# A change to a kernel

A Trainium2 kernel in raw Bass. Each change is traced through the code before it is run; then its result is given, and at the end why.

## The inputs

From the reference program:

~~~python
D_MODEL = 1024
BATCH = 1
SEQ = 512
DEPTH = 1
HEAD_DIM = 64
N_ATTN_HEADS = 8
N_KV_GROUPS = 2
HEADS_PER_GROUP = N_ATTN_HEADS // N_KV_GROUPS
ATTN_WIDTH = N_ATTN_HEADS * HEAD_DIM
CONV_WIDTH = D_MODEL - ATTN_WIDTH
KV_WIDTH = N_KV_GROUPS * HEAD_DIM
N_BRANCH = 3
CMP_BLOCK = 32
CMP_STRIDE = 16
CMP_HIDDEN = 4 * HEAD_DIM
SEL_BLOCK = 64
SEL_TOPK = 16
WINDOW = 512
Q_BLOCK = 128
CONV_K = 3
D_FF = 4 * D_MODEL
IN_WIDTH = ATTN_WIDTH + 6 * KV_WIDTH + N_BRANCH * N_ATTN_HEADS + 3 * CONV_WIDTH
EPS = 1e-6
NEG = -1e30
FORCE_BONUS = 1e4
CHUNK = 64
N_MOD = 6
M_HEADS = 4
M_QK_DIM = 128
M_V_DIM = 256
M_QK_WIDTH = M_HEADS * M_QK_DIM
M_V_WIDTH = M_HEADS * M_V_DIM
CONV_WIDTH_2 = 4
A_HEADS = 8
Q_LORA = 384
KV_LORA = 256
QK_NOPE = 128
QK_ROPE = 64
V_HEAD = 128
A_V_WIDTH = A_HEADS * V_HEAD
ROPE_THETA = 10000.0
N_BRANCHES = 2
IN_SIZES = (M_QK_WIDTH, M_QK_WIDTH, M_V_WIDTH, M_V_WIDTH, M_HEADS, M_HEADS,
            Q_LORA, KV_LORA, QK_ROPE, N_BRANCHES * D_MODEL)
def setup_inputs(seed=0):
    out = dict(first_inputs(seed))
    for name, value in second_inputs(seed + 1).items():
        if name != "x":
            out[name + "_2"] = value
    return out
def setup_inputs(seed=0):
    import zlib
    import numpy as np
    out = dict(_drawn_inputs(seed))
    spreads = {}
    factors = {'g_q': 7.37,
     'g_k': 8.0,
     'b_cmp1': 8.0,
     'b_cmp2': 7.417,
     'g_out': 3.832,
     'g_ffn_norm': 3.667,
     'mod_b_2': 4.92,
     'norm1_g_2': 8.0,
     'conv_w_2': 2.841,
     'conv_b_2': 200.0,
     'igate_b_2': 200.0,
     'fgate_b_2': 7.639,
     'q_norm_g_2': 8.0,
     'kv_norm_g_2': 8.0,
     'w_uq_2': 4.741,
     'norm2_g_2': 7.352,
     'b_group_2': 7.872,
     'b_router_2': 26.764,
     'final_norm_g_2': 21.048}
    for name, (base, spread) in spreads.items():
        noise = np.random.default_rng([zlib.crc32(name.encode()), seed]).standard_normal(out[name].shape)
        drawn = base * np.exp(spread * noise) if base else spread * noise
        out[name] = __import__('jax').numpy.asarray(drawn.astype(out[name].dtype))
    for name, factor in factors.items():
        out[name] = (out[name] * factor).astype(out[name].dtype)
    return out
~~~

## The kernel

This version passes the check below. Parts that the changes do not touch are left out, as marked.

~~~python
from contextlib import ExitStack
import concourse.bass as bass
import numpy as np
from concourse import mybir
F32 = mybir.dt.float32
F32R = mybir.dt.float32r
I32 = mybir.dt.int32
ALU = mybir.AluOpType
ACT = mybir.ActivationFunctionType
AX = mybir.AxisListType
P = 128
T = 512
D = 1024
NT = T // P
KT = D // P
PC = 256
PIECE = KT * PC
# ... lines 18 to 29 left out
def ffn_pieces():
    return [(n, r, j) for r in range(FQ) for n in ("up", "down") for j in range(4)]
MOD_PIECES = 24
MH = 4
MV = 256
AH = 8
NE = 32
# ... lines 37 to 45 stand in the diff
    return ([("qk", j) for j in range(4)] + [("om", j) for j in range(4)] + [("vm", j) for j in range(4)]
            + [("c3", j) for j in range(3)]
            + [(n, j) for j in range(4) for n in ("gm", "bm")]
            + [("qn", 0), ("qn", 1), ("qr",), ("va",), ("kn",)]
            + [(n, j) for j in range(4) for n in ("ga", "ba")]
            + [("wout", j) for j in range(4)])
# ... lines 52 to 60 left out
def columns(fields):
    at, out = 0, {}
    for name, n in fields:
        out[name] = (at, at + n)
        at += n
    out["_"] = (0, at)
    return out
PAR = columns([("g_mix", 8), ("g_ffn", 8), ("g_out", 8), ("g_q", 1), ("g_k", 3), ("b_cmp1", 4), ("pe", 32),
# ... lines 69 to 74 stand in the diff
CON = columns([("ident", P), ("tri", P), ("one", 1), ("mhalf", 1)])
BIAS = columns([("alibi", NH * T), ("cmpb", NT * NH * 32), ("cmpm", NT * 32)])
def plan_groups():
# ... lines 78 to 143 left out
GRING = 3
# ... lines 145 to 175 left out
def build(nc, x, wp, par_d, con_d, smw_d, bias_d, par2_d, smw2_d, tab2_d, tab3_d, wexp, out):
    with ExitStack() as ctx:
        def sb(name, n, dt=F32):
            return ctx.enter_context(nc.sbuf_tensor(name, [P, n], dt))
        sems = {}
        def S(name):
            if name not in sems:
                sems[name] = ctx.enter_context(nc.semaphore(name))
            return sems[name]
        X = sb("X", NT * D)
        raw = sb("raw", 2 * PIECE)
        par = sb("par", PAR["_"][1])
        con = sb("con", CON["_"][1])
        smh, sml = sb("smh", SMW2["_"][1], F32R), sb("sml", SMW2["_"][1], F32R)
        st = sb("st", 384)
        arena = sb("arena", 18560)
        with ExitStack() as dense:
            def part(name, n, dt=F32R):
                return dense.enter_context(nc.sbuf_tensor(name, [P, n], dt))
# ... lines 195 to 202 stand in the diff
        Xv = X[:, :].rearrange("p (t n) -> p t n", t=NT)
        def AR(a, n):
            return arena[:, a:a + n]
        def cols(t, table, name):
            a, b = table[name]
            return t[:, a:b]
        ident = cols(con, CON, "ident")
        one = cols(con, CON, "one")
# ... lines 211 to 235 left out
        SP = AR(16512, 1024).rearrange("p (r n) -> p r n", r=2)
# ... lines 237 to 311 left out
        va = Xv
        Ch, Cl = Yhv, Ylv
        tga = AR(16384, 1024).rearrange("p (r n) -> p r n", r=2)
        tba = AR(15360, 1024).rearrange("p (r n) -> p r n", r=2)
        g1row = AR(4096, 1024)
        wtmp = AR(5120, 1024).rearrange("p (r n) -> p r n", r=2)
# ... lines 318 to 329 stand in the diff
            return AR(at[0] - n, n)
        def v3(n):
            return AT(NT * n).rearrange("p (t n) -> p t n", t=NT)
        Lg, gsh, gex, okey = v3(36), v3(4), v3(4), v3(4)
        oh_g, insh, key8, oh1, oh2, d2 = v3(4), v3(8), v3(8), v3(8), v3(8), v3(8)
        gmx, gsum, pg, km, m1, m2, e2, w1c, w2c = (AT(NT) for _ in range(9))
        slots = AT(8)
        ing4 = AT(NT * 32)
        A1, A2, Aa, Sl, Tmp = v3(32), v3(32), v3(32), v3(32), v3(32)
        cntc, nbc, pend = AT(1), AT(1), AT(1)
# ... lines 340 to 360 stand in the diff
        G = [ctx.enter_context(nc.psum_tensor(f"G{i}", [P, 512], F32)) for i in range(GRING)]
        SA = [ctx.enter_context(nc.psum_tensor(f"SA{i}", [P, 512], F32)) for i in range(2)]
        PB = [ctx.enter_context(nc.psum_tensor(f"PB{i}", [P, 512], F32)) for i in range(2)]
# ... lines 364 to 366 left out
        def wait_group(eng, what, i):
            eng.wait_ge(S("group_filled"), GIDX[what, i] + 1)
            return G[GIDX[what, i] % GRING]
        def free_group(ins, what, i):
            ins.then_inc(S("bank_freed_" + GROUPS[GIDX[what, i]][2]), 1)
        def wait_freed(eng, what, i):
            e, n = freed_count(GIDX[what, i])
            eng.wait_ge(S("bank_freed_" + e), n)
# ... lines 375 to 385 left out
        def wait_raw(eng, p):
            slot, loaded, count = raw_slot(p)
            eng.wait_ge(loaded, 16 * count)
# ... lines 389 to 391 left out
        aunits = [(q, h) for q in range(NT) for h in range(AH)]
        M0, A0 = len(units), len(units) + len(munits)
        MSCALE = 0.25 * 128 ** -0.5
        ASCALE = 192 ** -0.5
# ... lines 396 to 408 stand in the diff
            sp.dma_start(par[:, :], par_d).then_inc(S("par_loaded"), 16)
            sp.dma_start(smw, smw_d).then_inc(S("smw_loaded"), 16)
# ... lines 411 to 417 stand in the diff
                        wait_group(sp, "wo", 0)
                    if p[1] >= 2:
# ... lines 420 to 431 stand in the diff
                    sp.wait_ge(S("rows_normed"), 3 * NT)
                    sp.dma_start(x_spill, X[:, :]).then_inc(S("x_spilled"), 16)
                if p == ("vm", 0):
# ... lines 435 to 445 left out
                if p == ("wout", 0):
                    sp.wait_ge(S("values_summed"), A0 + len(aunits))
                    sp.dma_start(X[:, :], x_spill).then_inc(S("x_back"), 16)
                if n == 1:
# ... lines 450 to 471 stand in the diff
            sp.wait_ge(S("stored"), 16 * NT)
        @block.gpsimd
        def _(pool):
            c = [0]
            def own(ins):
                c[0] += 1
                ins.then_inc(S("pool_step"), 1)
                pool.wait_ge(S("pool_step"), c[0])
            def low(p):
                s = SPL[p]
                pool.wait_ge(S("high_split"), s + 1)
                pool.tensor_tensor(wl[:, split_slot(s)], wait_raw(pool, p), wh[:, split_slot(s)].bitcast(F32),
                                   ALU.subtract).then_inc(S("low_split"), 1)
# ... lines 485 to 491 left out
            rstd_of(rstd, ms, ss, NT, D).then_inc(S("rstd_x"), 1)
            pool.wait_ge(S("smh_done"), 1)
            pool.tensor_tensor(sml[:, 0:SMW["_"][1]], smw, smh[:, 0:SMW["_"][1]].bitcast(F32), ALU.subtract).then_inc(S("sml_done"), 1)
# ... lines 495 to 499 left out
            for j in range(2):
# ... lines 501 to 503 left out
                pool.tensor_tensor(rq, mq, mhalf.unsqueeze(2).to_broadcast([P, NT, 4]), ALU.pow).then_inc(S("rstd_q"), 1)
# ... lines 505 to 508 left out
            pool.tensor_tensor(rsk[0:32, :], msk[0:32, :], mhalf[0:32, :].to_broadcast([32, 2]), ALU.pow).then_inc(S("rstd_kc"), 1)
# ... lines 510 to 519 left out
            rstd_of(rstd, ms, ss, NT, D).then_inc(S("rstd_x"), 1)
# ... lines 521 to 525 left out
            rstd_of(rstd2, ms2, ss2, NT, D).then_inc(S("rstd_x"), 1)
            pool.wait_ge(S("smh_done"), 2)
            pool.tensor_tensor(sml[:, :], smw2, smh[:, :].bitcast(F32), ALU.subtract).then_inc(S("sml_done"), 1)
# ... lines 529 to 535 left out
            pool.tensor_tensor(rsc, msc, mhalf.to_broadcast([P, 8]), ALU.pow).then_inc(S("rstd_c"), 1)
            for p in sp_list[NC3 + 1:]:
                low(p)
            pool.wait_ge(S("ss_x"), 4)
# ... lines 540 to 564 stand in the diff
                        .then_inc(S(f"picked{t}"), 16)
            for t in range(NT):
                pool.wait_ge(S("ss_f"), t + 1)
                own(pool.tensor_scalar(msf[:, t:t + 1], ssf[:, t:t + 1], 1.0 / D, EPS, ALU.mult, ALU.add))
                pool.tensor_tensor(rsf[:, t:t + 1], msf[:, t:t + 1], mhalf, ALU.pow).then_inc(S("rstd_f"), 1)
        @block.scalar
        def _(act):
            c = [0]
            def own(ins):
                c[0] += 1
                ins.then_inc(S("act_step"), 1)
                act.wait_ge(S("act_step"), c[0])
            sp_list = split_pieces()
            def high(s):
# ... lines 579 to 582 left out
                act.activation(wh[:, split_slot(s)], wait_raw(act, sp_list[s]), ACT.Copy).then_inc(S("high_split"), 1)
# ... lines 584 to 591 left out
            def norm_rows(n, dst, factor):
                act.wait_ge(S("rstd_x"), n + 1)
                for t in (1, 2):
                    act.activation(dst[:, t, :], Xv[:, t, :], ACT.Copy, scale=factor[:, t:t + 1]).then_inc(S("rows_normed"), 1)
            def transposed_high(what, n, dst, scale):
                for f in range(n):
                    b = wait_group(act, what, f)
                    act.activation(dst[:, f, :], b[:, :], ACT.Copy, scale=scale[:, f:f + 1]).then_inc(S(what + "_high"), 1)
            squares(0, hraw, ss, None)
            act.wait_ge(S("par_loaded"), 16)
            act.activation(cond_t, cols(par, PAR, "c"), ACT.Tanh, scale=0.5).then_inc(S("cond_tanh"), 1)
            norm_rows(0, hraw, rstd)
            act.wait_ge(S("smw_loaded"), 16)
            act.activation(smh[:, 0:SMW["_"][1]], smw, ACT.Copy).then_inc(S("smh_done"), 1)
# ... lines 606 to 780 left out
            for f in range(5):
                b = wait_group(act, "cT2", f)
                act.activation(Ch[:, f, :], b[:, :], ACT.Copy, scale=cols(par, PAR2, "g_cq")[:, f:f + 1] if f < 3 else cols(par, PAR2, "g_ckv")[:, f - 3:f - 2]).then_inc(S("cT2_high"), 1)
# ... lines 784 to 801 left out
            def aunit(u):
                q, h = aunits[u]
                nk = (q + 1) * P
                act.wait_ge(S("score_biased"), A0 + u + 1)
                act.activation(SP3[:, u % 2, 0:nk], SP3[:, u % 2, 0:nk], ACT.Exp, scale=-1.0, bias=nmax2[:, u % 2:u % 2 + 1],
                               accum_out=rsum2[:, (q % 2) * 8 + h:(q % 2) * 8 + h + 1]).then_inc(S("probs_ready"), 1)
            for t in range(len(aunits) + 4):
                if t < len(aunits):
                    aunit(t)
                if t >= 11 and (t - 11) % 8 == 0:
                    q = (t - 11) // 8
                    for i in range(2):
                        b = wait_group(act, "yaT", 2 * q + i)
                        act.activation(Yhv[:, 4 * i:4 * i + 4, q * P:(q + 1) * P], b[:, :].rearrange("p (f n) -> p f n", f=4), ACT.Copy).then_inc(S("yaT_high"), 1)
            for j in range(4):
                high(s)
                s += 1
                for f in range(2):
                    i = 2 * j + f
                    b = wait_group(act, "ga", i)
# ... lines 822 to 826 left out
            for f in range(KT):
                act.wait_ge(S("merged_done"), f + 1)
                act.activation(Hhv[:, f, :], merged[:, f, :], ACT.Copy).then_inc(S("merged_high"), 1)
# ... lines 830 to 836 left out
            for i in range(2):
                b = wait_group(act, "g2r", i)
                r = slice(BS * i, BS * i + BS)
                free_group(act.activation(g2row[r, :], b[r, :], ACT.Copy, scale=0.5), "g2r", i)
            norm_rows(3, hraw3, rstd2)
            for f in range(KT):
                b = wait_group(act, "h3", f)
                act.activation(Hhv[:, f, :], b[:, :], ACT.Identity, scale=aff2[:, f:f + 1], bias=modv[:, 3, f:f + 1]).then_inc(S("h3_high"), 1)
            act.wait_ge(S("group_shifted"), 1)
# ... lines 846 to 861 stand in the diff
                        act.sem_inc(S(f"y_stored{u}"), 32)
            for t in range(NT):
                act.wait_ge(S("x_final"), t + 1)
                act.activation(r12[:, t, 0, :], Xv[:, t, :], ACT.Square, accum_out=ssf[:, t:t + 1]).then_inc(S("ss_f"), 1)
        @block.vector
        def _(dve):
            c = [0]
            def own(ins):
                c[0] += 1
                ins.then_inc(S("dve_step"), 1)
                dve.wait_ge(S("dve_step"), c[0])
# ... lines 873 to 880 left out
            def norm_rows(n, dst, factor):
                dve.wait_ge(S("rstd_x"), n + 1)
                for t in (0, 3):
                    dve.tensor_scalar(dst[:, t, :], Xv[:, t, :], factor[:, t:t + 1], None, ALU.mult).then_inc(S("rows_normed"), 1)
# ... lines 885 to 903 left out
            dve.tensor_reduce(ssqk[:, 0:16].rearrange("p (c o) -> p c o", o=1), AR(14464, 1024).rearrange("p (c d) -> p c d", d=HD), AX.X, ALU.add).then_inc(S("ss_k"), 1)
            dve.wait_ge(S("ss_k"), 1)
            pe = cols(par, PAR, "pe").rearrange("p (c b a) -> p c b a", c=2, b=2)
            for c4 in range(4):
                b = wait_group(dve, "cT", c4)
                for half in range(2):
                    r = slice(64 * half, 64 * half + 64)
                    for a in range(2):
                        src = b[r, 16 * a:16 * a + 496].rearrange("p (i s) -> p s i", s=16)[:, half:16:2, :]
# ... lines 913 to 940 left out
            for i in range(4):
                b = wait_group(dve, "cmp1", i)
                half = cpre[:, (i // 2) * 256:(i // 2 + 1) * 256]
# ... lines 944 to 1347 left out
            for j in range(4):
                for tp in range(2):
                    i = 2 * j + tp
                    b = wait_group(dve, "wout", i)
# ... lines 1352 to 1355 left out
                    free_group(dve.tensor_tensor(xs, xs, w, ALU.add), "wout", i)
            square_last(hraw3, ss2, "wout", 7)
            norm_rows(3, hraw3, rstd2)
            dve.wait_ge(S("tab3_loaded"), 16)
            ftmp3 = xgT.rearrange("p u k n -> p u (k n)")
            for f in range(KT):
                b = wait_group(dve, "h3", f)
                dve.wait_ge(S("h3_high"), f + 1)
                own(dve.tensor_scalar(ftmp3[:, f % 2, :], b[:, :], aff2[:, f:f + 1], modv[:, 3, f:f + 1], ALU.mult, ALU.add))
                free_group(dve.tensor_tensor(Hlv[:, f, :], ftmp3[:, f % 2, :], Hhv[:, f, :].bitcast(F32), ALU.subtract), "h3", f)
# ... lines 1366 to 1373 left out
            wait_freed(dve, "h3", KT - 1)
            b = wait_group(dve, "gr", 0)
            free_group(dve.tensor_copy(gr_rows, b[0:36, :]), "gr", 0)
# ... lines 1377 to 1381 left out
            dve.tensor_tensor(gsh, Lg[:, :, 0:4], bc(gmx, 4), ALU.subtract).then_inc(S("group_shifted"), 1)
# ... lines 1383 to 1391 left out
            dve.tensor_reduce(m2.unsqueeze(2), d2, AX.X, ALU.max).then_inc(S("second_ready"), 1)
# ... lines 1393 to 1406 left out
            own(dve.tensor_tensor(w1c, pg, gsum, ALU.mult))
            own(dve.tensor_tensor(w2c, w1c, e2, ALU.mult))
            b = wait_group(dve, "cnt", 0)
# ... lines 1410 to 1429 stand in the diff
                own(dve.tensor_reduce(slots[:, 4 * k:4 * k + 4].unsqueeze(2), Tmp, AX.X, ALU.add))
            own(dve.tensor_copy(dst_i[:, :], slots))
            own(dve.tensor_scalar(dst_ri[:, :], dst_i[:, :], BS - 1, None, ALU.bitwise_and))
            own(dve.tensor_copy(dst_r, dst_ri[:, :]))
            own(dve.tensor_tensor(dst_b, slots, dst_r, ALU.subtract))
            iota_b = cols(tab3, TAB3, "iota_b").unsqueeze(1).to_broadcast([P, 8, NBLK + 2])
            own(dve.tensor_tensor(block_tok, iota_b, dst_b.unsqueeze(2).to_broadcast([P, 8, NBLK + 2]), ALU.is_equal))
            own(dve.tensor_tensor(block_tok, block_tok, cols(tab3, TAB3, "tok").unsqueeze(2).to_broadcast([P, 8, NBLK + 2]), ALU.mult))
# ... lines 1438 to 1470 stand in the diff
                dve.scalar_tensor_tensor(Xv[:, t, :], r12[:, t, 1, :], w2c[:, t:t + 1], Xv[:, t, :], ALU.mult, ALU.add).then_inc(S("x_final"), 1)
                if t:
                    final(t - 1)
            final(NT - 1)
        @block.tensor
        def _(pe):
# ... lines 1477 to 1485 left out
            def filled(ins):
                ins.then_inc(S("group_filled"), 1)
# ... lines 1488 to 1496 left out
            def rows(what, p, act=None, kts=range(KT), names=None, ready=None):
                h, l = act or (Hhv, Hlv)
                a, b = (w.rearrange("p (k n) -> p k n", n=PC) for w in weights(p))
                for tp in range(2):
                    bank = group(what, names[tp] if names else tp)
                    for j in range(2):
                        t = 2 * tp + j
                        for k in kts:
                            if ready is not None and tp == j == 0:
                                pe.wait_ge(S("ffn_sq"), ready + k + 1)
# ... lines 1507 to 1809 left out
            for i in range(8):
                t, half = divmod(i, 2)
# ... lines 1812 to 1823 left out
            def ascores(u):
# ... lines 1825 to 1829 left out
                pe.matmul(SA[u % 2][:, 0:nk], qrT[r, h // 2, q * P:(q + 1) * P], krT[r, 0:nk], start=False, stop=True).then_inc(S("scores_ready"), 1)
            def aturned(u):
                q, h = aunits[u]
                pe.wait_ge(S("probs_ready"), M0 + u + 1)
                pe.wait_ge(S("pt_copied"), A0 + u - 1)
# ... lines 1835 to 1837 left out
            def avalues(u):
                q, h = aunits[u]
                pe.wait_ge(S("pt_copied"), A0 + u + 1)
# ... lines 1841 to 1886 left out
            for t in range(NT):
                for k in range(t + 1):
                    ins = pe.matmul(bank[:, 32 * t:32 * t + 32], tri if k == t else one.to_broadcast([P, P]), Aa[:, k, :], start=k == 0, stop=k == t)
            filled(ins)
            pe.wait_ge(S("nb_ready"), 1)
            bank = group("pstart", 0)
            pe.matmul(bank[:, 0:32], nbc[0:32, :].to_broadcast([32, P]), triex[0:32, :], start=True, stop=True)
# ... lines 1894 to 1945 stand in the diff
def _col(v):
    return v.reshape(-1, P).T
# ... lines 1948 to 1951 left out
def _piece(inp, p):
    k, c = p[0], PC
    w, w2 = inp["w_in"][0], inp["w_in_2"][0]
    first = {"kcvc": 512, "ksvs": 768, "kwvw": 1024}
# ... lines 1956 to 2019 left out
def kernel(**inputs):
# ... lines 2021 to 2026 left out
    tab3 = np.concatenate([_rows(np.arange(32, 0, -1)), _rows(np.arange(NBLK)), _rows(BS * np.arange(8) + 1),
# ... lines 2028 to 2039 left out
    arrays, args = {}, []
    for name, a in laid.items():
        a = np.ascontiguousarray(a)
        arrays[f"in_{name}_dram"] = a
        args.append(nc.dram_tensor(f"in_{name}_dram", a.shape, mybir.dt.from_np(a.dtype), kind="ExternalInput").ap())
# ... lines 2045 to 2048 left out
~~~

## The check

Each version is built for the chip and then run in the instruction-level simulator with its race detector on. The run must end, and the outputs must be finite and agree with the reference within bounds. A version can fail by a data race, a semaphore race, a deadlock, NaN or inf, wrong values, a read of memory that it has not written, or a refusal by the build. The simulator fills memory that was never written with NaN and refuses most reads of bytes that still belong to an earlier tile. The race detector takes semaphore waits and drains, with what follows from them, as order. Queue order serves between TensorE's matmuls and transposes, except in the row-tile case below; on another engine it does not order a compute instruction's write after an earlier compute instruction's read, whatever the distance. It also counts as data races, when nothing orders them, two engines on one PSUM bank and 32-partition quadrant, reads included; two matmuls from different row tiles of one tiling mode into one bank and quadrant; and two Pool instructions in which different Q7 cores both read or both write the same 16 partitions, the cores being counted from each operand's start partition. A wait on an engine's compute instruction covers its earlier compute instructions. Most reads of SBUF or PSUM bytes last written under another tensor's name are refused, padding included.

## Change 1, to the kernel above

~~~diff
--- before.py
+++ after.py
@@ -37,9 +37,11 @@
 NEG_ = 4
 EG = NE // NEG_
 BS = 64
-NBLK = 48
-MIN_BLK = 2 * T // BS
+OVER = 16
+NBLK = NE + OVER
+AHEAD = 4
 WE = 3 * PIECE
+NSLOT = 6
 WS = 4
 CQ, CKV = 384, 256
 def mixer_pieces():
@@ -69,6 +71,7 @@
                ("conv_w", 12), ("w_cmp2", 256), ("b_cmp2", 128), ("c", 8), ("mod_b", 48)])
 PAR2 = columns([("g_1", 8), ("g_2", 8), ("conv_w2", 32), ("conv_b2", 8), ("g_cq", 3), ("g_ckv", 2), ("b_if", 8), ("b_gr", 36)])
 TAB3 = columns([("dec", 32), ("iota", NBLK), ("thr", 8), ("tok", 2 * NT), ("iota_r", BS), ("iota_b", NBLK + 2), ("final_g", D)])
+TAB3_N = TAB3["final_g"][0]
 SMW = columns([("gl", KT * 24)])
 SMW2 = columns([("if", KT * 8), ("gr", KT * 36)])
 TAB2 = columns([("cos", NT * 32), ("sin", NT * 32), ("causal", T), ("chunk", T)])
@@ -195,8 +198,9 @@
             wh, wl = part("wh", 2 * PIECE), part("wl", 2 * PIECE)
             Hh, Hl = part("Hh", KT * T), part("Hl", KT * T)
             Yh, Yl = part("Yh", KT * T), part("Yl", KT * T)
-        wgu2, wgu3, wdn2, wdn3 = sb("wgu2", 2 * PIECE), sb("wgu3", 2 * PIECE), sb("wdn2", PIECE), sb("wdn3", PIECE)
-        yb_ = sb("yb", D)
+        gu_w = [sb(f"gu_w{i}", 2 * PIECE) for i in range(2)]
+        dn_h, gu_h, dn_l = sb("dn_h", PIECE), sb("gu_h", 2 * PIECE), sb("dn_l", PIECE)
+        gu_y, dn_y = sb("gu_y", 2 * PIECE), [sb(f"dn_y{i}", PIECE) for i in range(2)]
         smw = arena[:, 0:SMW["_"][1]]
         smw2 = arena[:, 0:SMW2["_"][1]]
         x_spill = nc.dram_tensor("x_spill", (P, NT * D), F32).ap()
@@ -318,12 +322,14 @@
         xn_rows = nc.dram_tensor("xn_rows", (T, D), F32).ap()
         y_rows = nc.dram_tensor("y_rows", (NBLK * BS, D), F32).ap()
         hraw3 = AR(0, 4096).rearrange("p (t n) -> p t n", t=NT)
-        wgu = [AR(0, 2 * PIECE), AR(2 * PIECE, 2 * PIECE), wgu2[:, :], wgu3[:, :]]
-        wdn = [AR(4 * PIECE, PIECE), AR(5 * PIECE, PIECE), wdn2[:, :], wdn3[:, :]]
+        wgu = [AR(3 * PIECE, 2 * PIECE), gu_y[:, :], gu_w[0][:, :], gu_w[1][:, :], AR(PIECE, 2 * PIECE), gu_h[:, :]]
+        wdn = [AR(5 * PIECE, PIECE), dn_y[0][:, :], dn_y[1][:, :], AR(0, PIECE), dn_h[:, :], dn_l[:, :]]
         xgT = AR(12288, 1024).rearrange("p (u k n) -> p u k n", u=2, k=KT)
         g2row = AR(13312, 512)
-        tab3 = AR(14336, TAB3["_"][1])
-        at = [14336 + TAB3["_"][1]]
+        yb = AR(13824, D).rearrange("p (u n) -> p u n", u=2)
+        tab3 = AR(14848, TAB3_N)
+        at = [14848 + TAB3_N]
+        final_g = gu_w[0][:, 0:D]
         def AT(n):
             at[0] += n
             assert at[0] <= 18560
@@ -340,21 +346,21 @@
         nb8 = AT(8)
         triex = AT(32)
         ps64 = AT(32)
-        cmpe = AT(NBLK)
-        bexpf = AT(NBLK)
+        own64 = AT(32)
+        cmpe = AT(OVER)
+        bexpf = AT(OVER)
         dst_r, dst_b = AT(8), AT(8)
         dst_ri = AT(8).bitcast(I32)
         place = AR(12288, 8 * BS).rearrange("p (c n) -> p c n", c=8)
         block_tok = AR(12288 + 8 * BS, 8 * (NBLK + 2)).rearrange("p (c n) -> p c n", c=8)
-        bexp_i = AT(NBLK).bitcast(I32)
-        slot_i = AT(NBLK + 2).bitcast(I32)
+        bexp_i = AT(OVER).bitcast(I32)
+        slot_i = AT(NBLK + AHEAD).bitcast(I32)
         dst_i = AT(8).bitcast(I32)
         idxc = AT(WS).bitcast(I32)
         nblkf = AT(1)
         nblk_i = AT(1).bitcast(I32)
-        tanhg = AT(2 * 128).rearrange("p (u n) -> p u n", u=2)
-        acth = AT(2 * 128).rearrange("p (u n) -> p u n", u=2)
-        yb = yb_[:, :].rearrange("p (u n) -> p u n", u=2)
+        actf = AT(2 * P).rearrange("p (u n) -> p u n", u=2)
+        tanhg, acth = (raw[BS:P, n:n + 512].rearrange("p (u n) -> p u n", u=2) for n in (0, 512))
         xg = raw[:, :].rearrange("p (u n) -> p u n", u=WS)
         r12 = AR(0, 8192).rearrange("p (t k n) -> p t k n", t=NT, k=2)
         ssf, msf, rsf = AT(NT), AT(NT), AT(NT)
@@ -396,13 +402,24 @@
         def bc4(a):
             return a.unsqueeze(3).to_broadcast([P, NT, NEG_, EG])
         XT = [G[0], G[1]]
-        GB, UB = [G[2], SA[0]], [SA[1], PB[0]]
+        GU, AB = [G[2], SA[0]], [SA[1], PB[0]]
         YB = [PB[1], OB]
+        def xg_count(b):
+            return 16 * (b // AHEAD) + 16
+        def slot_count(b):
+            return 16 * (b // NSLOT) + 16
+        def over_slot(v):
+            s = (NE + WS + v) % NSLOT
+            return s, 16 * len(range(s, NE, NSLOT))
         def SPsq(f):
             return AR(10368 + 512 * f, 512) if f < 3 else PTs[:, 0, :]
         block = ctx.enter_context(nc.Block())
         @block.sync
         def _(sp):
+            def expert_gu(b):
+                sp.dma_start(wgu[b % NSLOT], wexp[b, :, 0:2 * PIECE]).then_inc(S(f"gu_loaded{b % NSLOT}"), 16)
+            def expert_dn(b):
+                sp.dma_start(wdn[b % NSLOT], wexp[b, :, 2 * PIECE:WE]).then_inc(S(f"down_loaded{b % NSLOT}"), 16)
             for t in range(NT):
                 sp.dma_start(Xv[:, t:t + 1, :], x.rearrange("(t p) n -> p t n", p=P)[:, t:t + 1, :]).then_inc(S(f"x_loaded{t}"), 16)
             sp.dma_start(con[:, :], con_d).then_inc(S("con_loaded"), 16)
@@ -411,7 +428,7 @@
             for n, p in enumerate(ORDER):
                 if p == ("bg", 0):
                     sp.wait_ge(S("bias_loaded"), 16)
-                    for k in range(MIN_BLK * BS, NBLK * BS, T):
+                    for k in range(NE * BS, NBLK * BS, T):
                         sp.dma_start(y_rows[k:k + T, :].rearrange("(t p) n -> p t n", p=P), AR(0, 4096).rearrange("p (t n) -> p t n", t=NT)).then_inc(S("rows_filled"), 16)
                 if p[0] == "mod":
                     if p[1] == 0:
@@ -420,12 +437,17 @@
                         sp.wait_ge(S("mod_summed"), p[1] - 1)
                 elif SPL[p] >= 2:
                     sp.wait_ge(S("low_split"), SPL[p] - 1)
+                if p == ("ga", 2):
+                    sp.wait_ge(S("scores_ready"), A0 + len(aunits))
+                    sp.wait_ge(S("score_biased"), A0 + len(aunits))
+                    expert_gu(0)
+                    expert_dn(0)
                 slot, loaded, _ = raw_slot(p)
                 sp.dma_start(slot, wp[n]).then_inc(loaded, 16)
                 if p == ("qk", 0):
                     wait_freed(sp, "mod", MOD_PIECES - 1)
                     wait_group(sp, "down", 0)
-                    sp.wait_ge(S("rows_filled"), 16 * (NBLK - MIN_BLK) * BS // T)
+                    sp.wait_ge(S("rows_filled"), 16 * OVER * BS // T)
                     sp.dma_start(par[:, 0:PAR2["_"][1]], par2_d).then_inc(S("par2_loaded"), 16)
                     sp.dma_start(smw2, smw2_d).then_inc(S("smw2_loaded"), 16)
                 if p == ("om", 0):
@@ -450,22 +472,44 @@
                     sp.wait_ge(S("sml_done"), 1)
                     sp.dma_start(AR(0, BIAS["_"][1]), bias_d).then_inc(S("bias_loaded"), 16)
             wait_freed(sp, "ba", 7)
-            sp.dma_start(tab3, tab3_d).then_inc(S("tab3_loaded"), 16)
+            sp.dma_start(tab3, tab3_d[:, 0:TAB3_N]).then_inc(S("tab3_loaded"), 16)
+            expert_gu(1)
+            expert_dn(1)
+            expert_dn(2)
+            wait_group(sp, "wout", 7)
+            expert_gu(2)
+            expert_gu(3)
             sp.wait_ge(S("rows_normed"), 4 * NT)
             sp.dma_start(xn_rows.rearrange("(t p) n -> p t n", p=P), hraw3).then_inc(S("xn_stored"), 16)
             sp.wait_ge(S("xn_stored"), 16)
+            wait_group(sp, "h3", KT - 1)
+            wait_freed(sp, "wout", 7)
+            expert_gu(4)
+            expert_dn(3)
+            wait_group(sp, "gr", 0)
+            expert_dn(4)
+            expert_gu(5)
+            expert_dn(5)
+            for b in range(NE - NSLOT):
+                sp.wait_ge(S("up_ready"), b + 1)
+                expert_gu(b + NSLOT)
+                sp.wait_ge(S("y_ready"), b + 1)
+                expert_dn(b + NSLOT)
             sp.wait_ge(S("bexp_ready"), 1)
-            blocks = sp.value_load(nblk_i[0:1, :], min_val=0, max_val=NBLK)
-            with sp.Fori(0, NBLK // WS) as i:
+            blocks = sp.value_load(nblk_i[0:1, :], min_val=0, max_val=OVER)
+            with sp.Fori(0, OVER // WS) as i:
                 for v in range(WS):
                     with sp.If(WS * i + v < blocks):
                         e = sp.value_load(bexp_i[0:1, bass.ds(WS * i + v, 1)], min_val=0, max_val=NE - 1)
-                        sp.wait_ge(S("up_ready"), WS * i + v + 1)
-                        sp.dma_start(wgu[v].rearrange("p (o n) -> p o n", o=1),
-                                     wexp[bass.ds(e, 1), :, 0:2 * PIECE].rearrange("o p n -> p o n")).then_inc(S(f"gu_loaded{v}"), 16)
-                        sp.wait_ge(S("y_ready"), WS * i + v + 1)
-                        sp.dma_start(wdn[v].rearrange("p (o n) -> p o n", o=1),
-                                     wexp[bass.ds(e, 1), :, 2 * PIECE:WE].rearrange("o p n -> p o n")).then_inc(S(f"down_loaded{v}"), 16)
+                        s, _ = over_slot(v)
+                        sp.wait_ge(S("up_ready"), NE - WS + WS * i + v + 1)
+                        sp.dma_start(wgu[s].rearrange("p (o n) -> p o n", o=1),
+                                     wexp[bass.ds(e, 1), :, 0:2 * PIECE].rearrange("o p n -> p o n")).then_inc(S(f"gu_loaded{s}"), 16)
+                        sp.wait_ge(S("y_ready"), NE - WS + WS * i + v + 1)
+                        sp.dma_start(wdn[s].rearrange("p (o n) -> p o n", o=1),
+                                     wexp[bass.ds(e, 1), :, 2 * PIECE:WE].rearrange("o p n -> p o n")).then_inc(S(f"down_loaded{s}"), 16)
+            sp.wait_ge(S("y_ready"), NE)
+            sp.dma_start(final_g, tab3_d[:, TAB3_N:TAB3_N + D]).then_inc(S("final_g_loaded"), 16)
             for t in range(NT):
                 sp.wait_ge(S("out_ready"), t + 1)
                 sp.dma_start(out[t * P:(t + 1) * P, :], Xv[:, t, :]).then_inc(S("stored"), 16)
@@ -540,25 +584,26 @@
             pool.wait_ge(S("ss_last"), 4)
             rstd_of(rstd2, ms2, ss2, NT, D).then_inc(S("rstd_x"), 1)
             pool.wait_ge(S("slot_idx_ready"), 1)
+            pool.wait_ge(S("xn_stored"), 16)
+            for b in range(NE + AHEAD):
+                if b >= AHEAD:
+                    pool.wait_ge(S("xt_ready"), b - AHEAD + 1)
+                pool.indirect_dma_start(xg[0:BS, b % AHEAD, :], None, xn_rows, bass.IndirectOffsetOnAxis(ap=slot_i[0:BS, b:b + 1], axis=0))\
+                    .then_inc(S(f"xg_loaded{b % AHEAD}"), 16)
             pool.wait_ge(S("bexp_ready"), 1)
-            pool.wait_ge(S("xn_stored"), 16)
-            blocks = pool.value_load(nblk_i[0:1, :], min_val=0, max_val=NBLK)
-            def gather(b, u, turn):
-                if turn is not None:
-                    pool.wait_ge(S("xt_ready"), turn)
-                pool.tensor_copy(idxc[0:BS, u:u + 1], slot_i[0:BS, bass.ds(b, 1)]).then_inc(S("idx_ready"), 1)
-                pool.wait_ge(S("idx_ready"), b + 1)
-                pool.sem_inc(S("gather_turn"), 1)
-                pool.indirect_dma_start(xg[0:BS, u, :], None, xn_rows, bass.IndirectOffsetOnAxis(ap=idxc[0:BS, u:u + 1], axis=0))                    .then_inc(S(f"xg_loaded{u}"), 16)
-            gather(0, 0, None)
-            gather(1, 1, None)
-            with pool.Fori(0, NBLK // WS) as i:
+            blocks = pool.value_load(nblk_i[0:1, :], min_val=0, max_val=OVER)
+            with pool.Fori(0, OVER // WS) as i:
                 for v in range(WS):
                     with pool.If(WS * i + v < blocks):
-                        b, u = WS * i + v, v % 2
-                        gather(b + 2, (v + 2) % WS, b + 3)
+                        b = NE + WS * i + v
+                        pool.wait_ge(S("xt_ready"), b + 1)
+                        pool.tensor_copy(idxc[0:BS, v:v + 1], slot_i[0:BS, bass.ds(b + AHEAD, 1)]).then_inc(S("idx_ready"), 1)
+                        pool.wait_ge(S("idx_ready"), WS * i + v + 1)
+                        pool.sem_inc(S("gather_turn"), 1)
+                        pool.indirect_dma_start(xg[0:BS, v, :], None, xn_rows, bass.IndirectOffsetOnAxis(ap=idxc[0:BS, v:v + 1], axis=0))\
+                            .then_inc(S(f"xg_loaded{v}"), 16)
             for u in range(2):
-                pool.wait_ge(S(f"y_stored{u}"), 32 * (NBLK // 2) + 32)
+                pool.wait_ge(S(f"y_stored{u}"), 32 * (NBLK // 2))
             for t in range(NT):
                 for k in range(2):
                     pool.indirect_dma_start(r12[:, t, k, :], None, y_rows, bass.IndirectOffsetOnAxis(ap=dst_i[:, 4 * k + t:4 * k + t + 1], axis=0))\
@@ -846,16 +891,40 @@
             act.activation(gex, gsh, ACT.Exp).then_inc(S("group_exp"), 1)
             act.wait_ge(S("second_ready"), 1)
             act.activation(e2, m2, ACT.Exp).then_inc(S("second_exp"), 1)
+            def turned_copy(b):
+                act.wait_ge(S("act_turned"), b + 1)
+                if b >= 2:
+                    act.wait_ge(S("y_ready"), b - 1)
+                act.activation(actf[:, b % 2, :], AB[b % 2][:, 0:2 * BS], ACT.Copy).then_inc(S("act_copied"), 1)
+            def store(b):
+                act.wait_ge(S("y_copied"), b + 1)
+                for half in range(2):
+                    act.dma_start(y_rows[b * BS:(b + 1) * BS, half * 512:(half + 1) * 512], yb[BS * half:BS * half + BS, b % 2, :]).then_inc(S(f"y_stored{b % 2}"), 16)
+            for b in range(NE):
+                if b >= 1:
+                    turned_copy(b - 1)
+                act.wait_ge(S("up_ready"), b + 1)
+                if b >= 2:
+                    act.wait_ge(S("tanh_free"), b - 1)
+                act.activation(tanhg[:, b % 2, :], GU[b % 2][0:BS, 0:256], ACT.Tanh, scale=0.5).then_inc(S("tanh_ready"), 1)
+                if b >= 2:
+                    store(b - 2)
+            turned_copy(NE - 1)
+            for b in (NE - 2, NE - 1):
+                store(b)
             act.wait_ge(S("bexp_ready"), 1)
-            blocks = act.value_load(nblk_i[0:1, :], min_val=0, max_val=NBLK)
-            with act.Fori(0, NBLK // WS) as i:
+            blocks = act.value_load(nblk_i[0:1, :], min_val=0, max_val=OVER)
+            with act.Fori(0, OVER // WS) as i:
                 for v in range(WS):
-                    b, u = WS * i + v, v % 2
-                    with act.If(b < blocks):
-                        act.wait_ge(S("gate_ready"), b + 1)
-                        act.wait_ge(S("tanh_free"), b + 3)
-                        act.activation(tanhg[:, u, :], GB[u][:, 0:128], ACT.Tanh, scale=0.5).then_inc(S("tanh_ready"), 1)
-                        act.wait_ge(S("y_copied"), b + 5)
+                    b, u = NE + WS * i + v, v % 2
+                    with act.If(WS * i + v < blocks):
+                        act.wait_ge(S("up_ready"), b + 1)
+                        act.wait_ge(S("tanh_free"), b - 1)
+                        act.activation(tanhg[:, u, :], GU[u][0:BS, 0:256], ACT.Tanh, scale=0.5).then_inc(S("tanh_ready"), 1)
+                        act.wait_ge(S("act_turned"), b + 1)
+                        act.wait_ge(S("y_ready"), b - 1)
+                        act.activation(actf[:, u, :], AB[u][:, 0:2 * BS], ACT.Copy).then_inc(S("act_copied"), 1)
+                        act.wait_ge(S("y_copied"), b + 1)
                         for half in range(2):
                             act.dma_start(y_rows[bass.ds(b * BS, BS), half * 512:(half + 1) * 512], yb[BS * half:BS * half + BS, u, :]).then_inc(S(f"y_stored{u}"), 16)
                     with act.Else():
@@ -1410,20 +1479,24 @@
             free_group(dve.tensor_copy(cntc[0:32, :], b[0:32, 0:1]), "cnt", 0)
             wait_freed(dve, "cnt", 0)
             own(dve.tensor_scalar(nb8[0:32, :], cols(tab3, TAB3, "thr")[0:32, :], cntc[0:32, :], None, ALU.is_le))
-            dve.tensor_reduce(nbc[0:32, :], nb8[0:32, :], AX.X, ALU.add).then_inc(S("nb_ready"), 1)
+            dve.tensor_reduce(nbc[0:32, :], nb8[0:32, 1:8], AX.X, ALU.add).then_inc(S("nb_ready"), 1)
             b = wait_group(dve, "rank", 0)
             free_group(dve.tensor_tensor(Sl, b[:, 0:128].rearrange("p (t n) -> p t n", t=NT), Aa, ALU.subtract), "rank", 0)
             b = wait_group(dve, "pstart", 0)
-            own(dve.tensor_scalar(ps64, b[:, 0:32], float(BS), None, ALU.mult))
+            own(dve.tensor_scalar(ps64, b[:, 0:32], float(BS), float((NE - 1) * BS), ALU.mult, ALU.add))
             own(dve.tensor_copy(nblkf, b[:, 33:34]))
             free_group(dve.tensor_copy(pend[0:32, :], b[0:32, 32:33]), "pstart", 0)
             wait_freed(dve, "pstart", 0)
-            dve.tensor_scalar(cmpe[0:32, :], cols(tab3, TAB3, "iota")[0:32, :], pend[0:32, :], None, ALU.is_ge).then_inc(S("ended_ready"), 1)
+            dve.tensor_scalar(cmpe[0:32, :], cols(tab3, TAB3, "iota")[0:32, 0:OVER], pend[0:32, :], None, ALU.is_ge).then_inc(S("ended_ready"), 1)
             b = wait_group(dve, "bexp", 0)
-            free_group(dve.tensor_scalar(bexpf, b[:, 0:NBLK], float(NE - 1), None, ALU.min), "bexp", 0)
+            free_group(dve.tensor_scalar(bexpf, b[:, 0:OVER], float(NE - 1), None, ALU.min), "bexp", 0)
             wait_freed(dve, "bexp", 0)
             own(dve.tensor_copy(nblk_i, nblkf))
             dve.tensor_copy(bexp_i[:, :], bexpf).then_inc(S("bexp_ready"), 1)
+            own(dve.tensor_tensor(own64, cols(tab3, TAB3, "iota_b")[:, 0:NE], ps64, ALU.subtract))
+            own(dve.tensor_scalar(Tmp, Sl, float(BS), None, ALU.is_lt))
+            own(dve.tensor_tensor(Tmp, Tmp, own64.unsqueeze(1).to_broadcast([P, NT, 32]), ALU.mult))
+            own(dve.tensor_tensor(Sl, Sl, Tmp, ALU.add))
             own(dve.tensor_tensor(Sl, Sl, ps64.unsqueeze(1).to_broadcast([P, NT, 32]), ALU.add))
             for A, k in ((A1, 0), (A2, 1)):
                 own(dve.tensor_tensor(Tmp, A, Sl, ALU.mult))
@@ -1438,33 +1511,51 @@
             dve.tensor_tensor(place, cols(tab3, TAB3, "iota_r").unsqueeze(1).to_broadcast([P, 8, BS]),
                               dst_r.unsqueeze(2).to_broadcast([P, 8, BS]), ALU.is_equal).then_inc(S("places_ready"), 1)
             b = wait_group(dve, "slots", 0)
-            dve.tensor_copy(slot_i[0:BS, :], b[0:BS, 0:NBLK + 2]).then_inc(S("slot_idx_ready"), 1)
+            own(dve.memset(slot_i[0:BS, NBLK + 2:NBLK + AHEAD].bitcast(F32), 0.0))
+            dve.tensor_copy(slot_i[0:BS, 0:NBLK + 2], b[0:BS, 0:NBLK + 2]).then_inc(S("slot_idx_ready"), 1)
             a2b = aff2.unsqueeze(2).to_broadcast([P, KT, BS])
             s2b = modv[:, 3, :].unsqueeze(2).to_broadcast([P, KT, BS])
             def scale_shift(b, u):
-                dve.wait_ge(S("xt_ready"), b + 5)
+                dve.wait_ge(S("xt_ready"), b + 1)
                 dve.tensor_tensor(xgT[:, u, :, :], XT[u][:, :].rearrange("p (k n) -> p k n", k=KT), a2b, ALU.mult).then_inc(S("xt_scaled"), 1)
                 dve.wait_ge(S("xt_scaled"), b + 1)
                 dve.tensor_tensor(xgT[:, u, :, :], xgT[:, u, :, :], s2b, ALU.add).then_inc(S("xgT_ready"), 1)
-            blocks = dve.value_load(nblk_i[0:1, :], min_val=0, max_val=NBLK)
-            scale_shift(0, 0)
-            with dve.Fori(0, NBLK // WS) as i:
+            def gated(b, u):
+                dve.wait_ge(S("tanh_ready"), b + 1)
+                dve.scalar_tensor_tensor(acth[:, u, :], tanhg[:, u, :], 1.0, GU[u][0:BS, 0:256], ALU.add, ALU.mult).then_inc(S("tanh_free"), 1)
+                dve.wait_ge(S("tanh_free"), b + 1)
+                dve.tensor_tensor(acth[:, u, :], acth[:, u, :], GU[u][BS:2 * BS, 0:256], ALU.mult).then_inc(S("act_whole"), 1)
+            def row_out(b):
+                dve.wait_ge(S("y_ready"), b + 1)
+                if b >= 2:
+                    dve.wait_ge(S(f"y_stored{b % 2}"), 32 * (b // 2))
+                dve.tensor_tensor(yb[:, b % 2, :], YB[b % 2][:, :], g2row, ALU.mult).then_inc(S("y_copied"), 1)
+            for b in range(2):
+                scale_shift(b, b)
+            for b in range(NE):
+                if b >= 2:
+                    dve.wait_ge(S("act_turned"), b - 1)
+                gated(b, b % 2)
+                scale_shift(b + 2, b % 2)
+                if b >= 1:
+                    row_out(b - 1)
+            row_out(NE - 1)
+            dve.wait_ge(S("bexp_ready"), 1)
+            blocks = dve.value_load(nblk_i[0:1, :], min_val=0, max_val=OVER)
+            with dve.Fori(0, OVER // WS) as i:
                 for v in range(WS):
-                    b, u = WS * i + v, v % 2
-                    with dve.If(b < blocks):
-                        dve.wait_ge(S("tanh_ready"), b + 1)
-                        dve.wait_ge(S("y_ready"), b + 3)
-                        dve.scalar_tensor_tensor(acth[:, u, :], tanhg[:, u, :], 1.0, GB[u][:, 0:128], ALU.add, ALU.mult).then_inc(S("tanh_free"), 1)
-                        dve.wait_ge(S("tanh_free"), b + 5)
-                        dve.wait_ge(S("up_ready"), b + 5)
-                        dve.tensor_tensor(acth[:, u, :], acth[:, u, :], UB[u][:, 0:128], ALU.mult).then_inc(S("act_whole"), 1)
-                        scale_shift(b + 1, 1 - u)
-                        dve.wait_ge(S("y_ready"), b + 5)
-                        dve.wait_ge(S(f"y_stored{u}"), 64 * i + 32 * (v // 2) + 32)
+                    b, u = NE + WS * i + v, v % 2
+                    with dve.If(WS * i + v < blocks):
+                        dve.wait_ge(S("act_turned"), b - 1)
+                        gated(b, u)
+                        scale_shift(b + 2, u)
+                        dve.wait_ge(S("y_ready"), b + 1)
+                        dve.wait_ge(S(f"y_stored{u}"), 32 * (NE // 2) + 64 * i + 32 * (v // 2))
                         dve.tensor_tensor(yb[:, u, :], YB[u][:, :], g2row, ALU.mult).then_inc(S("y_copied"), 1)
+            dve.wait_ge(S("final_g_loaded"), 16)
             def final(t):
                 dve.wait_ge(S("rstd_f"), t + 1)
-                dve.scalar_tensor_tensor(Xv[:, t, :], Xv[:, t, :], rsf[:, t:t + 1], cols(tab3, TAB3, "final_g"), ALU.mult, ALU.mult).then_inc(S("out_ready"), 1)
+                dve.scalar_tensor_tensor(Xv[:, t, :], Xv[:, t, :], rsf[:, t:t + 1], final_g, ALU.mult, ALU.mult).then_inc(S("out_ready"), 1)
             for t in range(NT):
                 dve.wait_ge(S(f"picked{t}"), 32)
                 own(dve.scalar_tensor_tensor(Xv[:, t, :], r12[:, t, 0, :], w1c[:, t:t + 1], Xv[:, t, :], ALU.mult, ALU.add))
@@ -1894,52 +1985,90 @@
             pe.matmul(bank[0:32, 32:33], tri[0:32, 0:32], nbc[0:32, :], start=True, stop=True)
             ins = pe.matmul(bank[:, 33:34], one[0:32, :].to_broadcast([32, P]), nbc[0:32, :], start=True, stop=True)
             filled(ins)
-            pe.sem_inc(S("up_ready"), 1)
             pe.wait_ge(S("ended_ready"), 1)
             bank = group("bexp", 0)
-            filled(pe.matmul(bank[:, 0:NBLK], one[0:32, :].to_broadcast([32, P]), cmpe[0:32, :], start=True, stop=True))
+            filled(pe.matmul(bank[:, 0:OVER], one[0:32, :].to_broadcast([32, P]), cmpe[0:32, :], start=True, stop=True))
             pe.wait_ge(S("places_ready"), 1)
             bank = group("slots", 0)
             for c in range(8):
                 ins = pe.matmul(bank[0:BS, 0:NBLK + 2], place[:, c, :], block_tok[:, c, :], start=c == 0, stop=c == 7)
             filled(ins)
             pe.wait_ge(S("slot_idx_ready"), 1)
-            for n in ("xt_ready", "y_ready", "tanh_free", "y_copied"):
-                pe.sem_inc(S(n), 4)
-            for u in range(2):
-                pe.sem_inc(S(f"y_stored{u}"), 32)
-            def rows_transposed(b, u, v, loaded):
-                pe.wait_ge(S(f"xg_loaded{v}"), loaded)
+            def gate_up(b, u, s):
+                wg = wgu[s].rearrange("p (j k n) -> p j k n", j=2, k=KT)
+                for k in range(KT):
+                    for j in range(2):
+                        ins = pe.matmul(GU[u][BS * j:BS * j + BS, 0:256], xgT[:, u, k, :], wg[:, j, k, :], start=k == 0, stop=k == KT - 1)
+                ins.then_inc(S("up_ready"), 1)
+            def down(b, u, s):
+                wd = wdn[s].rearrange("p (k n) -> p k n", k=2)
+                for k in range(2):
+                    for half in range(2):
+                        ins = pe.matmul(YB[u][BS * half:BS * half + BS, :], actf[:, u, k * BS:(k + 1) * BS], wd[:, k, half * 512:(half + 1) * 512],
+                                        start=k == 0, stop=k == 1)
+                ins.then_inc(S("y_ready"), 1)
+            def rows_turned(u, v, first):
                 for k in range(KT):
                     args = XT[u][:, k * BS:(k + 1) * BS], xg[0:BS, v, k * P:(k + 1) * P], ident[0:BS, 0:BS]
-                    ins = pe.transpose(*args) if k else pe.matmul(*args, start=True, stop=True)
+                    ins = first(*args) if k == 0 else pe.transpose(*args)
                 ins.then_inc(S("xt_ready"), 1)
+            def act_turned(u, first):
+                for f in range(2):
+                    args = AB[u][:, f * BS:(f + 1) * BS], acth[:, u, f * P:(f + 1) * P], ident[BS:P, BS:P]
+                    ins = first(*args) if f == 0 else pe.transpose(*args)
+                ins.then_inc(S("act_turned"), 1)
+            def turn_and_down(b):
+                pe.wait_ge(S("act_whole"), b + 1)
+                if b >= 2:
+                    pe.wait_ge(S("act_copied"), b - 1)
+                act_turned(b % 2, pe.transpose)
+                if b + 3 < NE + 2:
+                    rows_of(b + 3)
+                pe.wait_ge(S(f"down_loaded{b % NSLOT}"), slot_count(b))
+                pe.wait_ge(S("act_copied"), b + 1)
+                if b >= 2:
+                    pe.wait_ge(S("y_copied"), b - 1)
+                down(b, b % 2, b % NSLOT)
+            def rows_of(b):
+                pe.wait_ge(S(f"xg_loaded{b % AHEAD}"), xg_count(b))
+                if b >= 2:
+                    pe.wait_ge(S("xgT_ready"), b - 1)
+                rows_turned(b % 2, b % AHEAD, pe.transpose)
+            def turned_by_matmul(out, src, idn):
+                return pe.matmul(out, src, idn, start=True, stop=True)
+            rows_of(0)
+            rows_of(1)
+            for b in range(NE):
+                pe.wait_ge(S("xgT_ready"), b + 1)
+                pe.wait_ge(S(f"gu_loaded{b % NSLOT}"), slot_count(b))
+                if b >= 2:
+                    pe.wait_ge(S("act_whole"), b - 1)
+                gate_up(b, b % 2, b % NSLOT)
+                if b == 0:
+                    rows_of(2)
+                else:
+                    turn_and_down(b - 1)
+            turn_and_down(NE - 1)
             pe.wait_ge(S("bexp_ready"), 1)
-            blocks = pe.value_load(nblk_i[0:1, :], min_val=0, max_val=NBLK)
-            rows_transposed(0, 0, 0, 16)
-            pe.sem_inc(S("up_ready"), 3)
-            with pe.Fori(0, NBLK // WS) as i:
+            blocks = pe.value_load(nblk_i[0:1, :], min_val=0, max_val=OVER)
+            with pe.Fori(0, OVER // WS) as i:
                 for v in range(WS):
-                    b, u = WS * i + v, v % 2
-                    with pe.If(b < blocks):
-                        wg = wgu[v].rearrange("p (j k n) -> p j k n", j=2, k=KT)
-                        wd = wdn[v].rearrange("p (k n) -> p k n", k=2)
+                    b, u = NE + WS * i + v, v % 2
+                    with pe.If(WS * i + v < blocks):
+                        s, before = over_slot(v)
                         pe.wait_ge(S("xgT_ready"), b + 1)
-                        pe.wait_ge(S(f"gu_loaded{v}"), 16 * i + 16)
-                        for j, bank, ready in ((0, GB[u], "gate_ready"), (1, UB[u], "up_ready")):
-                            for f in range(2):
-                                for k in range(KT):
-                                    ins = pe.matmul(bank[:, f * BS:(f + 1) * BS], wg[:, j, k, f * P:(f + 1) * P], xgT[:, u, k, :], start=k == 0, stop=k == KT - 1)
-                            ins.then_inc(S(ready), 1)
-                        rows_transposed(b + 1, 1 - u, (v + 1) % WS, 16 * i + 16 * ((v + 1) // WS) + 16)
-                        pe.wait_ge(S(f"down_loaded{v}"), 16 * i + 16)
+                        pe.wait_ge(S(f"gu_loaded{s}"), before + 16 * i + 16)
+                        pe.wait_ge(S("act_whole"), b - 1)
+                        gate_up(b, u, s)
+                        pe.wait_ge(S(f"xg_loaded{(v + 2) % WS}"), xg_count(NE) + 16 * i + 16 * ((v + 2) // WS))
+                        rows_turned(u, (v + 2) % WS, turned_by_matmul)
                         pe.wait_ge(S("act_whole"), b + 1)
-                        pe.wait_ge(S("y_copied"), b + 3)
-                        for k in range(2):
-                            for half in range(2):
-                                ins = pe.matmul(YB[u][BS * half:BS * half + BS, :], acth[:, u, k * BS:(k + 1) * BS], wd[:, k, half * 512:(half + 1) * 512],
-                                                start=k == 0, stop=k == 1)
-                        ins.then_inc(S("y_ready"), 1)
+                        pe.wait_ge(S("act_copied"), b - 1)
+                        act_turned(u, turned_by_matmul)
+                        pe.wait_ge(S(f"down_loaded{s}"), before + 16 * i + 16)
+                        pe.wait_ge(S("act_copied"), b + 1)
+                        pe.wait_ge(S("y_copied"), b - 1)
+                        down(b, u, s)
 def _kxn(w):
     k, n = w.shape
     return w.reshape(k // P, P, n).transpose(1, 0, 2).reshape(P, -1)
~~~

### Trace

1. Hunks in order.
- Constants: OVER=16, NBLK=32+16=48 (unchanged value), AHEAD=4, NSLOT=6. TAB3_N excludes final_g.
- Buffers: wgu2/3, wdn2/3 and yb_ go. In come gu_w0/1 (2 PIECE each), dn_h, gu_h, dn_l, gu_y, dn_y0/1. wgu and wdn become six-slot rings; yb moves to AR(13824), tab3 to AR(14848).
- AT list: own64, actf; cmpe, bexpf, bexp_i shrink; slot_i grows to 52; tanhg and acth move to raw[64:128].
- Banks: GU=[G2,SA0], AB=[SA1,PB0], YB=[PB1,OB].
- sync: static loads for 32 experts, early load at ("ga",2), overflow loop of at most 16 blocks, final_g load.
- gpsimd: 36 static gathers, then a loop. scalar: tanh, turned copy, stores. vector: routing arithmetic, gated, scale_shift, row_out. tensor: gate_up with tokens stationary, act_turned, down.

2. Space. PIECE = 8*256 = 2048 floats. Is the dense stack still open when gu_w and the others are allocated? They sit outside `with ExitStack() as dense`, as wgu2 did, so they reuse the dense region. Dense is wh, wl 4096 each and Hh, Hl, Yh, Yl 4096 each: 24576 floats. New tensors: gu_w 2*4096, dn_h 2048, gu_h 4096, dn_l 2048, gu_y 4096, dn_y 2*2048 = 24576 floats. That equals the dense total exactly, so nothing grows past it. The layout: gu_w0 = wh, gu_w1 = wl, dn_h + first half of gu_h = Hh [0:4096), gu_h second half + dn_l = Hl, gu_y = Yh, dn_y = Yl. In detail dn_h takes Hh 0:2048, gu_h takes Hh 2048:4096 and Hl 0:2048, dn_l takes Hl 2048:4096.

3. Arena rings. PIECE multiples: wdn[3] AR(0,2048), wgu[4] AR(2048,4096), wgu[0] AR(6144,4096), wdn[0] AR(10240,2048) to 12288. Disjoint. xgT 12288..13312, g2row 13312..13824, yb 13824..14848, tab3 14848 onward. TAB3_N = 32+48+8+8+64+50 = 210, so AT begins at 15058.
AT sum: Lg 144, gsh/gex/okey 48, making 192; oh_g 16, five v3(8) 160: 368; nine AT(4) 36: 404; slots 8: 412; ing4 128: 540; five v3(32) 640: 1180; cntc, nbc, pend 3: 1183; nb8 8, triex 32, ps64 32, own64 32: 1287; cmpe, bexpf 32: 1319; dst_r, dst_b, dst_ri 24: 1343; bexp_i 16, slot_i 52, dst_i 8, idxc 4, two 1s: 1425 with nblk; actf 256: 1681; ssf etc. 12: 1693. 15058+1693 = 16751, below 18560. The region up to 16384 held tga/tba and SP at 16512; only the tail (actf or ssf) crosses.

4. place AR(12288,512) and block_tok AR(12800, 400) end at 13200, inside xgT. Both are consumed by the slots matmul before scale_shift, which follows `wait_group(dve, "slots", 0)`. ftmp3 also lies in xgT, and its last use is covered by `wait_freed(dve, "h3", KT - 1)`. Closed.

5. Early load at ("ga",2): wgu[0]=AR(6144..10240), wdn[0]=AR(10240..12288). Which readers of that arena region remain? SPsq(f) = AR(10368+512f) for f < 3; waits are scores_ready and score_biased to A0+32. tba sits at 15360, tga at 16384, g1row at 4096..5120, wtmp at 5120..6144, all outside. Other residents of 6144..12288 (among them qrT, krT, kn) stand in omitted lines; the choice of waits suggests qrT/krT there, closed by the last score matmul. SPsq at 10368..11904 is used with conv_sq of the first block. Deciding declarations are left out. The load writes before the transpose p=("ga",2) load; nothing printed conflicts. The prior tab3 load wait `wait_freed(sp, "ba", 7)` remains for tab3 at 14848..15058, which is inside the old 14336 range: it formerly covered 14336.. to 14336+210+1024 = 15570.

6. expert_gu(1), dn(1), dn(2) after `wait_freed(sp, "ba", 7)`: these write gu_y = Yh and dn_y = Yl. Are all Yh/Yl readers done? Ch, Cl alias them and Yh holds yaT. The last readers are the ba group matmuls; freed ba 7 implies ba 7 filled, and a wait on PE covers its earlier ones. Low-part yaT writes into Yl preceded the matmuls. wout uses merged in Hh/Hl ("merged_high" writes Hhv). Closed.
After `wait_group(sp, "wout", 7)`: gu_w0, gu_w1 over wh, wl; wout 7 is the last weights consumer, so all splits were waited for. Closed. h3 writes Hh and Hl and gr reads them.

7. `wait_group(sp,"h3",KT-1)`, `wait_freed(sp,"wout",7)`, then expert_gu(4) into AR(2048..6144) and dn(3) into AR(0..2048). hraw3 is AR(0,4096): readers are the h3 transposes (PE, covered) and the xn store (waited). g1row and wtmp at 4096..6144 are read by DVE wout work, covered by freed wout 7. Square outputs into hraw3 come before norm_rows, which `rows_normed` 4*NT covers. Closed.
`wait_group(sp,"gr",0)`, then dn(4)=dn_h over Hh, gu(5), dn(5): gr is the last H reader. DVE reads Hhv for Hlv before gr; PE waits on those. Closed.

8. Names: most reads of bytes last written under another name are refused. gu_w0 is written wholly by DMA. final_g = gu_w0[:,0:1024], used after slot 2's last use. Slot 2 static users: 2,8,14,20,26 (26+6=32 stops). Overflow: over_slot(v) = (36+v)%6 = 0,1,2,3. So slot 2 is used in the overflow for v=2. The final_g load waits `y_ready >= NE` only, after the sync overflow loop. If an overflow v=2 block ran, expert load into wgu[2] at i, then the final_g load could overwrite before gate_up of that block! Check the slot: over_slot(2) = (32+4+2)%6 = 38%6 = 2. wgu[2] = gu_w[0]. Yes: with blocks ≥ 3, sync issues the load for overflow block 2 after `up_ready >= 28+2+1 = 31`, then dn after y_ready ≥ 31; the PE later waits gu_loaded2 and reads wgu[2] as overflow block 34. Sync leaves the loop and waits `y_ready >= 32`, which does not cover block 34 (its up_ready count is 35).9. A nearer conflict follows from the same function. `over_slot(0)` gives (32+4+0)%6 = 0, so overflow block 0 loads wgu[0]. The static users of slot 0 are 0,6,12,18,24,30, so `before` is 6*16 = 96. The guard before the load is `up_ready >= NE - WS + 0 + 1` = 29, which covers gate_up of static blocks 0..28. Static block 28 lives in slot 28%6 = 4, while slot 0 still belongs to block 30. Block 30's gate_up raises up_ready to 31. Sync's previous static waits stop at b=25 with up_ready 26 and y_ready 26. `bexp_ready` comes from routing and adds nothing about block 30. So nothing orders PE's read of wgu[0] for block 30 before the DMA write of overflow 0. The same holds for wdn[0] (y_ready ≥ 29) and, with v=1, slot 1: guard 30 against block 31, which needs 32. Slots 2 and 3 (last users 26, 27) are covered by 31 and 32.
Block 30's own load was issued once up_ready reached 25. Nothing requires its completion before the overflow load, so the two DMAs also overlap on write. By the Trainium skill's DMA page, two DMAs through one engine or queue are not ordered; only a completion semaphore is. As a side effect gu_loaded0 can reach 96 with increments of either load.

10. Does the overflow loop run on these inputs? There are 1024 assignments (512 tokens, two experts each) over 32 experts, and blocks counts the extra 64-row blocks of experts with more than 64 tokens. The nb change `nb8[..., 1:8]` drops the first block. b_router_2 is scaled 26.764 and b_group_2 7.872. Any expert with 65 tokens gives blocks ≥ 1. A near-uniform split (32 each) is needed to avoid it, which looks very unlikely.

11. Remaining places. gather: xg ring b%4, xg_count(b)=16*(b//4)+16; last static b=35 gives 144; overflow v=0 at i=0 waits slot 2 for xg_count(32)=144 plus 0 — block 34, slot 2, the 9th load: right. xg[0:64] and tanhg/acth at raw[64:128] are disjoint in partitions. Transpose of acth uses partitions 64..127 with ident[64:128,64:128]: matching. gated reads one PSUM tensor input per instruction, legal. y_stored: row_out(b≥2) waits 32*(b//2): b=2 needs 32, that is store(0). tanh_free: both the ready counts b-1 match. The deadlock check at b=0: PE gate_up(0), rows_of(2) waits xgT_ready 1; fine.

12. Row address arithmetic: Sl<64 adds iota_b - ps64, then + ps64 gives iota_b = 64e+1; otherwise ps64 with the (NE-1)*64 offset and rank ≥ 65 lands past 32*64. With start p+31*64+rank, rank 65 gives block 32+p. Consistent.

13. Ranking: the slot 0 overwrite of step 9 comes first, in wgu[0] against the block 30 load and gate_up. The final_g overwrite of step 8 comes later. Counts themselves let every wait be met, so no deadlock is expected. The forecast is a data race on an expert weight slot, with a semaphore race on gu_loaded0 as the nearest alternative.

Verdict before the run: it fails with a data race (chance of passing: 6 in 100).

### Result

The version failed with a data race.

~~~text
RaceCondition: Single-core race (core 0)
WRITE(arena) without proper synchronization with prior op WRITE(arena) that updates gu_loaded0 to 96, but this WRITE only waited on gu_loaded0 >= 80. Both are SDMA packets (numbered per (queue, engine) ring, over the whole run, in the order their producers registered them): prior is packets on HWDGE queue of SP (qSPDynamicHW) engines 0,1,2,3,4,5,6,7,8,9,10,11,12,13,14,15 (#194 on engine 0); current is packets on HWDGE queue of SP (qSPDynamicHW) engines 0,1,2,3,4,5,6,7,8,9,10,11,12,13,14,15 (#198 on engine 0): same ring (engine 0), but no packet from #194 up to (not including) #198 carries DMB  [cut]
Prior Instruction I-429 :  SP DMACopy wait:S[up_ready]>=25 out=[dt.float32@arena_set+6144:[[18560, 128], [1, 4096]]] in=[dt.float32@in_wexp_dram_set+23592960:[[6144, 128], [1, 4096]]] queue=qSPDynamicHW mode=Copy oob_is_err=True cce_op=AluOpType.bypass single_packet=False ant_dge_precooked=True  update:S[gu_loaded0]+=16
Current Instruction I-477 :  SP DMACopy out=[dt.float32@arena_set+6144:[[18560, 128], [1, 4096]], R64[SP_bcreg0_lo:SP_bcreg0_hi]] in=[dt.float32@in_wexp_dram_set:R[SP_tmp_475][[6144, 128], [1, 4096]], R64[SP_bcreg0_lo:SP_bcreg0_hi]] queue=qSPDynamicHW mode=Copy oob_is_err=True cce_op=AluOpType.bypass single_packet=False ant_dge_precooked=True  update:S[gu_loaded0]+=16
~~~

## Trying a fix

Step 9 found it: I-429 is block 30's load into `arena+6144`, bringing `gu_loaded0` to 96; I-477 is overflow `v` = 0, with only 80 known. `over_slot` must name the slot of block `NE - WS + v`, which both guards count; `+ WS` is the slip.

~~~diff
--- before.py
+++ after.py
@@ -410,5 +410,5 @@
             return 16 * (b // NSLOT) + 16
         def over_slot(v):
-            s = (NE + WS + v) % NSLOT
+            s = (NE - WS + v) % NSLOT
             return s, 16 * len(range(s, NE, NSLOT))
         def SPsq(f):
~~~

The overflow slots become 4, 5, 0 and 1, whose last static users are blocks 28 to 31, exactly what the counts 29 to 32 cover, for both weight rings. `before` follows `s`: 80, 80, 96, 96. Slot 2 leaves the overflow, so `final_g` is also safe behind `y_ready` 32. Later turns keep the same four slots and the same distance of four blocks. No space changes. The risk is a fault in the overflow loop or combine that the stop hid. Chance of passing: 88 in 100.

The patched version passed the check.

The run confirms that the one-line patch clears the reported fault on these inputs, and it bears out the forecast; the patched version was not run on a chip. The patch cures the fault: each overflow load now reuses the slot whose last static user its guard already counts. It adds no wait and gives up no part of the change. The printed code shows no other place to mend.

## Why change 1 failed

The rule here is that a load may reuse an expert slot only after a wait that counts the slot's last user. Before the change one ring of `WS` slots served every block. Four added counts on `up_ready` and `y_ready` made the guard `WS * i + v + 1` name the block four earlier, which was the last one in slot `v`. The change kept that distance of four but gave the static blocks a ring of six, which a slot map of the overflow that starts at `NE - WS` fits and one that starts at `NE + WS` does not.

A chip would be exposed too: the Trainium skill's DMA page says that the writes of two DMAs on one queue are not ordered, and block 30 could multiply with another expert's weights (not run).

The trace in hindsight. The forecast of a data race was right, and step 9 decided it.

Step 3 is false in "only the tail (actf or ssf) crosses": offset 16384 falls in `dst_r` (16377 to 16385), so `dst_b`, `slot_i` and others lie beyond it. Its "The region up to 16384 held tga/tba" is wrong for `tga`, which starts at 16384.

Step 10 is false in "A near-uniform split (32 each) is needed to avoid it": no expert above 64 tokens suffices. That the loop ran was a guess, which I-477 in the message settles.

Step 12 is false in "iota_b = 64e+1": `dst_b` is a multiple of 64, so the matching `iota_b` must be 64e. Its "rank ≥ 65" should be 64, by `is_lt` on a zero-based rank.

The `final_g` overwrite of step 8 is real with three or more overflow blocks (not run). The patched version lacks it, since its overflow never uses slot 2. Step 5 rested on left-out lines, and it calls the load of `("ga", 2)` a transpose, though `sp.dma_start(slot, wp[n])` is a plain copy.

To carry over. When a static ring of loads hands over to a dynamic loop with its own slot map, compute for each first overflow slot its last static user and compare that with the block the reuse wait proves. Check also any later tensor placed in one of those slots.
